# Rescheduling the deferred weight splits, the pool-weight load and the Strassen-style gate operand builds into the attention phase

A Trainium2 kernel in Tile, reviewed for correctness before it was run.

## The reference

~~~python
import jax, jax.numpy as jnp
from jax import lax
import numpy as np
D_MODEL = 1024
BATCH = 1
SEQ = 1024
DEPTH = 1
EPS = 1e-6
POOL_WINDOWS = (2, 4, 8, 16)
N_POOL_GROUPS = len(POOL_WINDOWS)
POOL_WIDTH = D_MODEL // 2
POOL_GC = POOL_WIDTH // N_POOL_GROUPS
HEAD_DIM = 64
N_Q_HEADS = (D_MODEL // 2) // HEAD_DIM
N_KV_HEADS = 2
GROUP = N_Q_HEADS // N_KV_HEADS
ATTN_WIDTH = N_Q_HEADS * HEAD_DIM
KV_WIDTH = N_KV_HEADS * HEAD_DIM
WINDOW = 128
BLOCK = 128
NEG_INF = -1e30
ROPE_THETA = 500000.0
ROT_DIM = HEAD_DIM // 4
N_BRANCHES = 2
GATE_WIDTH = N_BRANCHES * D_MODEL
IN_SPLITS = (POOL_WIDTH, POOL_WIDTH + ATTN_WIDTH, POOL_WIDTH + ATTN_WIDTH + KV_WIDTH,
             POOL_WIDTH + ATTN_WIDTH + 2 * KV_WIDTH)
IN_WIDTH = POOL_WIDTH + ATTN_WIDTH + 2 * KV_WIDTH + GATE_WIDTH
D_FF = 4 * D_MODEL
kernel_name = "hybrid_pool_swa_sink_gated_block"
def _rmsnorm(x, g):
    xf = x.astype(jnp.float32)
    r = lax.rsqrt(jnp.mean(xf * xf, axis=-1, keepdims=True) + EPS)
    return (xf * r * g.astype(jnp.float32)).astype(x.dtype)
def _partial_rotary(t, cos, sin):
    half = ROT_DIM // 2
    t1 = t[..., :half]
    t2 = t[..., half:ROT_DIM]
    c = cos[None, :, None, :].astype(t.dtype)
    s = sin[None, :, None, :].astype(t.dtype)
    return jnp.concatenate([t1 * c - t2 * s, t2 * c + t1 * s, t[..., ROT_DIM:]], axis=-1)
def _multiscale_pool(u, w_pool, pool_scale):
    B, S, _ = u.shape
    uf = u.astype(jnp.float32)
    cs = jnp.pad(jnp.cumsum(uf, axis=1), ((0, 0), (1, 0), (0, 0)))
    t = jnp.arange(S)
    pooled = []
    for gi, w in enumerate(POOL_WINDOWS):
        c = cs[..., gi * POOL_GC:(gi + 1) * POOL_GC]
        upper = c[:, 1:]
        lower = jnp.pad(c[:, :S + 1 - w], ((0, 0), (w - 1, 0), (0, 0)))
        count = jnp.minimum(t + 1, w).astype(jnp.float32)[None, :, None]
        pooled.append((upper - lower) / count)
    pooled = jnp.stack(pooled, axis=2)
    diff = (pooled - uf.reshape(B, S, N_POOL_GROUPS, POOL_GC)).astype(u.dtype)
    mixed = jnp.einsum('bsgc,gcd->bsgd', diff, w_pool)
    return mixed.reshape(B, S, POOL_WIDTH) * pool_scale
def _sliding_window_sink_attention(q, k, v, sinks):
    B, S = q.shape[0], q.shape[1]
    nb = S // BLOCK
    qb = q.reshape(B, nb, BLOCK, N_KV_HEADS, GROUP, HEAD_DIM)
    def with_prev(t):
        tb = t.reshape(B, nb, BLOCK, N_KV_HEADS, HEAD_DIM)
        prev = jnp.pad(tb[:, :-1], ((0, 0), (1, 0), (0, 0), (0, 0), (0, 0)))
        return jnp.concatenate([prev, tb], axis=2)
    kk = with_prev(k)
    vv = with_prev(v)
    scale = HEAD_DIM ** -0.5
    s = jnp.einsum('bnqhgd,bnkhd->bnhgqk', qb, kk).astype(jnp.float32) * scale
    qi = jnp.arange(BLOCK)[:, None]
    kj = jnp.arange(2 * BLOCK)[None, :]
    rel = qi + BLOCK - kj
    band = (rel >= 0) & (rel < WINDOW)
    has_prev = (jnp.arange(nb) > 0)[:, None, None] | (kj >= BLOCK)[None]
    valid = band[None] & has_prev
    s = jnp.where(valid[None, :, None, None], s, NEG_INF)
    sink = jnp.broadcast_to(sinks.astype(jnp.float32).reshape(1, 1, N_KV_HEADS, GROUP, 1, 1),
                            s.shape[:-1] + (1,))
    p = jax.nn.softmax(jnp.concatenate([s, sink], axis=-1), axis=-1)[..., :-1]
    o = jnp.einsum('bnhgqk,bnkhd->bnqhgd', p.astype(v.dtype), vv)
    return o.reshape(B, S, ATTN_WIDTH)
def setup_inputs(seed: int = 0) -> dict:
    key = jax.random.key(seed)
    ks = jax.random.split(key, 16)
    nrm = jax.random.normal
    f32 = jnp.float32
    def gain(k):
        return 1.0 + 0.1 * nrm(k, (DEPTH, D_MODEL), f32)
    return {
        "x": nrm(ks[0], (BATCH, SEQ, D_MODEL), f32),
        "g_mix_pre": gain(ks[1]),
        "w_in": nrm(ks[2], (DEPTH, D_MODEL, IN_WIDTH), f32) * D_MODEL ** -0.5,
        "b_in": 0.02 * nrm(ks[3], (DEPTH, IN_WIDTH), f32),
        "w_pool": nrm(ks[4], (DEPTH, N_POOL_GROUPS, POOL_GC, POOL_GC), f32) * POOL_GC ** -0.5,
        "pool_scale": 1.0 + 0.1 * nrm(ks[5], (DEPTH, POOL_WIDTH), f32),
        "attn_sinks": 0.5 * nrm(ks[6], (DEPTH, N_Q_HEADS), f32),
        "w_branch_pool": nrm(ks[7], (DEPTH, POOL_WIDTH, D_MODEL), f32) * POOL_WIDTH ** -0.5,
        "w_branch_attn": nrm(ks[8], (DEPTH, ATTN_WIDTH, D_MODEL), f32) * ATTN_WIDTH ** -0.5,
        "w_out": nrm(ks[9], (DEPTH, D_MODEL, D_MODEL), f32) * D_MODEL ** -0.5,
        "g_mix_post": gain(ks[10]),
        "g_mlp_pre": gain(ks[11]),
        "w_up": nrm(ks[12], (DEPTH, D_MODEL, D_FF), f32) * D_MODEL ** -0.5,
        "w_down": nrm(ks[13], (DEPTH, D_FF, D_MODEL), f32) * D_FF ** -0.5,
        "g_mlp_post": gain(ks[14]),
    }
def reference(x, g_mix_pre, w_in, b_in, w_pool, pool_scale, attn_sinks, w_branch_pool,
              w_branch_attn, w_out, g_mix_post, g_mlp_pre, w_up, w_down, g_mlp_post):
    B, S, _ = x.shape
    pos = jnp.arange(S, dtype=jnp.float32)
    inv_freq = ROPE_THETA ** (-jnp.arange(0, ROT_DIM, 2, dtype=jnp.float32) / ROT_DIM)
    ang = pos[:, None] * inv_freq[None, :]
    cos, sin = jnp.cos(ang), jnp.sin(ang)
    for l in range(DEPTH):
        h = _rmsnorm(x, g_mix_pre[l])
        proj = jnp.einsum('bsd,de->bse', h, w_in[l]) + b_in[l]
        u_pool, q, k, v, gates = jnp.split(proj, IN_SPLITS, axis=-1)
        y_pool = _multiscale_pool(u_pool, w_pool[l], pool_scale[l])
        q = _partial_rotary(q.reshape(B, S, N_Q_HEADS, HEAD_DIM), cos, sin)
        k = _partial_rotary(k.reshape(B, S, N_KV_HEADS, HEAD_DIM), cos, sin)
        v = v.reshape(B, S, N_KV_HEADS, HEAD_DIM)
        y_attn = _sliding_window_sink_attention(
            q.reshape(B, S, N_KV_HEADS, GROUP, HEAD_DIM), k, v, attn_sinks[l])
        g = jax.nn.sigmoid(gates.astype(jnp.float32)).astype(x.dtype)
        g_pool, g_attn = g[..., :D_MODEL], g[..., D_MODEL:]
        merged = (g_pool * jnp.einsum('bsc,cd->bsd', y_pool, w_branch_pool[l])
                  + g_attn * jnp.einsum('bsc,cd->bsd', y_attn, w_branch_attn[l]))
        mix = jnp.einsum('bsd,de->bse', merged, w_out[l])
        x = x + _rmsnorm(mix, g_mix_post[l])
        h2 = _rmsnorm(x, g_mlp_pre[l])
        ff = jnp.einsum('bsf,fd->bsd',
                        jnp.square(jax.nn.relu(jnp.einsum('bsd,df->bsf', h2, w_up[l]))), w_down[l])
        x = x + _rmsnorm(ff, g_mlp_post[l])
    return x
_drawn_inputs = setup_inputs
def setup_inputs(seed=0):
    import zlib
    import numpy as np
    out = dict(_drawn_inputs(seed))
    spreads = {}
    factors = {'b_in': 3.3, 'attn_sinks': 8.0}
    for name, (base, spread) in spreads.items():
        noise = np.random.default_rng([zlib.crc32(name.encode()), seed]).standard_normal(out[name].shape)
        drawn = base * np.exp(spread * noise) if base else spread * noise
        out[name] = __import__('jax').numpy.asarray(drawn.astype(out[name].dtype))
    for name, factor in factors.items():
        out[name] = (out[name] * factor).astype(out[name].dtype)
    return out
~~~

## The kernel before

This version passed the check below.

Parts that the change does not touch are left out, as marked.

~~~python
import numpy as np
from contextlib import ExitStack
import concourse.bass as bass
import concourse.tile as tile
from concourse import mybir
from concourse._compat import with_exitstack
F32 = mybir.dt.float32
F32R = mybir.dt.float32r
AF = mybir.ActivationFunctionType
ALU = mybir.AluOpType
AX = mybir.AxisListType
P = 128
S = 1024
D = 1024
NT = S // P
NK = D // P
EPS = 1e-6
NEG = -1e30
WINDOWS = (2, 4, 8, 16)
NH = 8
HD = 64
ROT = 16
THETA = 500000.0
F = 4096
NF = F // P
HEAD_ORDER = (0, 4, 1, 5, 2, 6, 3, 7)
PASSES = ((0, 0), (0, 1), (1, 0))
C_ID = 0
C_MASK = C_ID + P
C_COS = C_MASK + 2 * P
C_SIN = C_COS + NT * 8
C_CNT = C_SIN + NT * 8
C_N = C_CNT + 16
V_G = 0
V_BU = V_G + 8
V_BG = V_BU + 4
V_PS = V_BG + 16
V_ONE = V_PS + 4
V_N = V_ONE + 1
@with_exitstack
def block_kernel(ctx: ExitStack, tc, xt, x, consts, vecs, sinks, b_qkv, g_post, g_mlp, g_mlp_post,
# ... lines 42 to 44 left out
    cp = ctx.enter_context(tc.tile_pool(name="cp", bufs=1))
    bcp = ctx.enter_context(tc.tile_pool(name="bcp", bufs=2))
    st = ctx.enter_context(tc.tile_pool(name="st", bufs=3))
    wp = ctx.enter_context(tc.tile_pool(name="wp", bufs=6))
    sp = ctx.enter_context(tc.tile_pool(name="sp", bufs=3))
    psa_pool = tc.tile_pool(name="psa", bufs=1, space=bass.MemoryType.PSUM)
# ... lines 51 to 56 left out
    def stage(shape):
        return st.tile([P] + shape, F32, tag="st", name=nm("st"))
    def wslot(shape):
        return wp.tile([P] + shape, F32R, tag="wh", name=nm("wh"))
    yp_pool = tc.tile_pool(name="yy", bufs=4, side="right")
    yy = yp_pool.__enter__()
    ga_ = ctx.enter_context(tc.tile_pool(name="ga", bufs=6))
    ap_pool = tc.tile_pool(name="ap", bufs=1)
    ap_ = ap_pool.__enter__()
    def at(tag, bufs, shape, dt=F32):
        return ap_.tile([P] + shape, dt, tag=tag, name=nm(tag), bufs=bufs)
    def bank(tag, shape=None):
        return psum["pool"].tile([P] + (shape or [512]), F32, tag=tag, name=nm(tag), bufs=psum["bufs"][tag])
    def small(n=8, tag="sm"):
        return sp.tile([P, n], F32, tag=tag, name=nm(tag))
    def flat(t):
        return t.rearrange("p a b -> p (a b)")
    def f32(ap):
        return ap.bitcast(F32)
    def split(hi, lo, src, eng=dve, first=None):
        if first is None:
            act.copy(hi, src)
# ... lines 79 to 96 left out
    ROOT_D = D ** -0.5
# ... lines 98 to 116 left out
    cst = cp.tile([P, C_N], F32, name="cst")
    vec = cp.tile([P, V_N], F32, name="vec")
    snk = cp.tile([P, NH], F32, name="snk")
    nsnk = cp.tile([P, NH], F32, name="nsnk")
    r1 = cp.tile([P, NT], F32, name="r1")
    eps = cp.tile([P, 1], F32, name="eps")
    dve.memset(eps, EPS)
    pad = sp.tile([P, 32], F32, name="pad", bufs=1)
# ... lines 125 to 131 left out
    def bcast(src, n):
        t = bcp.tile([P, 1024], F32, tag="bc", name=nm("bc"))
        nc.sync.dma_start(t[:, :n], src.unsqueeze(0).broadcast_to([P, n]))
        return t
    xpool = tc.tile_pool(name="xp", bufs=16, side="right", reuse_waits="tile")
# ... lines 137 to 152 left out
    bq = {0: bq01[:, 0, :], 1: bq01[:, 1, :], 2: bank("mm"), 3: bank("mm")}
    bkv = {0: bank("at", [2, 256]), 2: bank("at", [2, 256])}
    bss = bank("at", [NT])
    sq = at("qkv", 3, [S])
    ones = vec[:, V_ONE:V_ONE + 1]
    for k in range(NK):
        xs = at("s4", 4, [S])
        ws = stage([768])
        if k < 2:
            nc.sync.dma_start(xs[:, :512], xt[k][:, :512])
            nc.sync.dma_start(ws, w_qkv[k])
            nc.sync.dma_start(xs[:, 512:], xt[k][:, 512:])
        else:
            nc.sync.dma_start(xs, xt[k])
            nc.sync.dma_start(ws, w_qkv[k])
        halves_ = [xp.tile([P, 2, 512], F32R, tag="x", name=nm("x")) for _ in range(2)]
        gk = vec[:, V_G + k:V_G + k + 1]
        q = wslot([2, 512]) if k < 6 else ga_.tile([P, 2, 512], F32R, tag="ga", name=nm("wq"))
        if k % 2 == 0:
            wkv.append(ga_.tile([P, 2, 2, 256], F32R, tag="ga", name=nm("wkv")))
        kv = wkv[-1]
        for th, t in enumerate(halves_):
            c = slice(th * 512, (th + 1) * 512)
            act.activation(t[:, 0, :], xs[:, c], AF.Identity, scale=gk)
            dve.scalar_tensor_tensor(t[:, 1, :], xs[:, c], gk, f32(t[:, 0, :]), ALU.mult, ALU.subtract)
            if th == 0:
                split(q[:, 0, :], q[:, 1, :], ws[:, :512])
                split(kv[:, 0, k % 2, :], kv[:, 1, k % 2, :], ws[:, 512:])
        if k == 0:
            act.activation(sq, xs, AF.Square)
        else:
            act.activation(xs, xs, AF.Square)
            (pool if k < NK - 1 else dve).tensor_tensor(sq, sq, xs, ALU.add)
        xs_.append(halves_)
        wq.append(q)
        for n in range(4):
            mm_q(n, k, bq[n])
# ... lines 190 to 198 left out
    act.activation(warm, r1[:, :1], AF.Exp)
    khi = at("khi", 1, [S], F32R)
    klo = at("klo", 1, [S], F32R)
    vs, dvs = {}, {}
    y = [[None, None], [None, None]]
    for th in range(2):
        for kh in range(2):
            y[th][kh] = yy.tile([P, 2, 512], F32, tag="y", name=nm("y"))
    qts = {}
    tfs = {}
    def pre_qkv(n):
        tf = y[1][n - 2].rearrange("p a b -> p (a b)") if n in (2, 3) else at("qkv", 3, [1024])
        tfs[n] = tf
        t = tf[:, :768].rearrange("p (h d) -> p h d", d=HD)
# ... lines 213 to 219 left out
        b = sp.tile([P, 10, 2, 8], F32, tag="rb", name=nm("rb"), bufs=1)
        eng = pool if n else dve
        eng.tensor_tensor(a, rot, c, ALU.mult)
        eng.tensor_tensor(b, rot, s, ALU.mult)
        eng.tensor_tensor(rot[:, :, 0, :], a[:, :, 0, :], b[:, :, 1, :], ALU.subtract)
        eng.tensor_tensor(rot[:, :, 1, :], a[:, :, 1, :], b[:, :, 0, :], ALU.add)
    vfs = {}
    def split_v(src, tag, bufs):
        t = at(tag, bufs, [2, 3, HD], F32R)
        pool.memset(f32(t[:, :, 1, :]), 0.0)
        split(t[:, 0, ::2, :], t[:, 1, ::2, :], src, pool, pool)
        return t.rearrange("p l a d -> p l (a d)")
    def post_qkv(n):
        tf = tfs.pop(n)
        t = tf[:, :768].rearrange("p (h d) -> p h d", d=HD)
        if n:
            bt, bk = bank("at"), bank("at")
        else:
            b = bank("sc", [2, 512])
# ... lines 239 to 241 left out
        pe.transpose(bk[:, :P], tf[:, 512:640], ident)
        qt = at("qt", 2, [2, 512], F32R)
        split(qt[:, 0, :], qt[:, 1, :], bt)
        ks = slice(n * P, (n + 1) * P)
        split(khi[:, ks], klo[:, ks], bk[:, :P])
        qts[n] = qt
        vf = at("vf", 3, [2, HD])
        pool.tensor_copy(vf, t[:, 10:12, :])
        vfs[n] = vf
        vs[n] = split_v(vf, "v", 4)
        if n:
            dv = at("df", 1, [2, HD])
            pool.tensor_tensor(dv, vf, vfs.pop(n - 1), ALU.subtract)
            dvs[n] = split_v(dv, "dv", 3)
    scores = {}
    SCALE = HD ** -0.5
    def wide(ap):
        return ap.unsqueeze(1).unsqueeze(1).broadcast_to([P, 2, 2, P])
    def score(n, g):
        qt = qts[n]
        k0 = max(n - 1, 0) * P
        nk = 2 * P if n else P
        if g == 0:
            scores[n] = at("s8", 3, [2, 4, P])
        s4 = scores[n][:, :, 2 * g:2 * g + 2, :]
        sb = bank("sc", [2, 2, 256])
        for i in range(2):
            m = 2 * g + i
            for j, (qx, kx) in enumerate(((0, klo), (1, khi), (0, khi))):
                for kv in range(2):
                    r = slice(kv * HD, (kv + 1) * HD)
                    pe.matmul(sb[:, kv, i, :nk], qt[r, qx, m * P:(m + 1) * P], kx[r, k0:k0 + nk],
                              start=j == 0, stop=j == 2)
        act.copy(s4, sb[:, :, :, nk - P:nk])
        prev[n, g] = s4, sb[:, :, :, :P] if n else wide(neg)
    prev, soft = {}, {}
    def score_prev(n, g):
        s4, other = prev.pop((n, g))
        dve.copy_predicated(s4, wide(from_prev), other)
    def softmax_max(n):
        s8 = scores[n].rearrange("p a b k -> p (a b) k")
        nmx, es, den = (sp.tile([P, NH], F32, tag=t, name=nm(t)) for t in ("nmx", "es", "den"))
# ... lines 284 to 287 left out
    def softmax_exp(n, heads):
# ... lines 289 to 291 left out
        for h in heads:
            act.activation(s8[:, h], s8[:, h], AF.Exp, scale=SCALE, bias=nmx[:, h:h + 1], accum_out=den[:, h:h + 1])
    def softmax_scale(n):
        s8, nmx, es, den = soft.pop(n)
        dve.tensor_tensor(den, den, es, ALU.add)
        dve.reciprocal(den, den)
        dve.tensor_tensor(s8, s8, den.unsqueeze(2).broadcast_to([P, NH, P]), ALU.mult)
    probs = {}
    def attend_t(n):
        s8 = scores.pop(n)
        pt = [at("s4", 4, [NH, P], F32R) for _ in range(2)]
        for kv in range(2):
            b = bank("at", [4, P])
            for m in range(4):
                pe.transpose(b[:, m], s8[:, kv, m], ident)
            split(*(t[:, 4 * kv:4 * kv + 4] for t in pt), b)
        probs[n] = pt, None
    def attend_own(n):
        if n:
            pt = probs[n][0]
            pc = [at("s4", 4, [NH, P], F32R) for _ in range(2)]
            for t, s in zip(pc, pt):
                dve.tensor_tensor(t, f32(s), own_t.unsqueeze(1).broadcast_to([P, NH, P]), ALU.mult)
            probs[n] = pt, pc
    def attend_v(n):
        pt, pc = probs.pop(n)
        yb = bank("at", [4, P])
        mms = [(v, p, kv, j) for v, p in (((vs[n - 1], pt), (dvs[n], pc)) if n else ((vs[0], pt),))
               for j in ((0, 0), (1, 0), (0, 1)) for kv in range(2)]
# ... lines 321 to 326 left out
    rb = bcp.tile([P, 1024], F32, tag="bc", name="rb_all")
    def make_rb():
        for th in range(2):
# ... lines 330 to 333 left out
            act.copy(rb[:, th * 512:(th + 1) * 512], b)
    def load_w(src, shape):
        ws = stage(shape)
        nc.sync.dma_start(ws, src)
        hi, lo = wslot(shape), wslot(shape)
        split(hi, lo, ws)
        return hi, lo
    def mm_fm(bs, whi, wlo, rhs, nk):
        for k in range(nk):
# ... lines 343 to 345 left out
            for th in range(2):
                pe.matmul(bs[th], wlo[:, k, :], rhs(k, 0, th), start=False, stop=k == nk - 1)
    def xr(k, hl, th):
        return xs_[k][th][:, hl, :]
    OPERAND = {1: "B11", 2: "B21", 3: "B22", 4: "T4", 5: "T1", 6: "T2", 7: "T3"}
    class Pairs:
        def __init__(self, src, big, result, close_first, close0, close1):
            self.src, self.big, self.result = src, big, result
            self.close_first, self.close0, self.close1 = close_first, close0, close1
            self.X = {n: [None] * 4 for n in OPERAND.values()}
            self.raw, self.w, self.sums, self.f0, self.b1 = {}, {}, {}, {}, {}
        def load(self, f, t=None):
            t = stage([NK, P]) if t is None else t
            nc.sync.dma_start(t, self.src[f])
            self.raw[f] = t
        def operand(self, p, i):
            r0, r1_ = self.raw[2 * p], self.raw.get(2 * p + 1)
            if i in (5, 6, 3):
                if p not in self.sums:
                    self.sums[p] = ga_.tile([P, 2, 4, P], F32, tag="ga", name=nm("ws"))
                    dve.tensor_tensor(self.sums[p][:, 0], r1_[:, :4], r1_[:, 4:], ALU.add)
                src, s2 = self.sums[p][:, 0], self.sums[p][:, 1]
                if i == 6:
                    dve.tensor_tensor(s2, src, r0[:, :4], ALU.subtract)
                    src = s2
                elif i == 3:
                    src = r0[:, 4:]
                    dve.tensor_tensor(src, src, s2, ALU.subtract)
            elif i == 7:
                src = r0[:, :4]
                dve.tensor_tensor(src, r0[:, :4], r1_[:, :4], ALU.subtract)
            else:
                src = r0[:, :4] if i == 1 else r0[:, 4:] if i == 2 else r1_[:, 4:]
            t = self.big([2, 4, P]) if i in (5, 6, 7) and p else wslot([2, 4, P])
            split(t[:, 0], t[:, 1], src)
            self.w[p, i] = t
        def prepare(self, p):
# ... lines 383 to 385 left out
        def mm(self, b, p, i, kts=range(4), after=False):
            w, xo = self.w[p, i], self.X[OPERAND[i]]
            for kt in kts:
                for j, (wh, xh) in enumerate(PASSES):
                    pe.matmul(b, w[:, wh, kt, :], xo[kt][:, xh, :], start=not after and kt == 0 and j == 0,
                              stop=kt == 3 and j == 2, skip_group_check=after)
        def m1(self, p, b, f=None):
            self.b1[p] = b
            self.mm(b, p, 1)
            self.f0[p] = self.result() if f is None else f
            act.copy(self.f0[p][:, 512:], b)
        def m2(self, p):
            b = self.b1.pop(p)
            self.mm(b, p, 2, after=True)
            self.close_first(self.f0[p][:, :512], b)
        def rest(self, p, f1, b6, b7, b5, done=(), then=None, b4=None):
            f0 = self.f0.pop(p)
            u2 = f0[:, 512:]
            if 6 not in done:
                self.mm(b6, p, 6)
            dve.tensor_tensor(u2, u2, b6, ALU.add)
            if p in self.b1:
                self.f0[p] = f0
                self.m2(p)
            if 7 not in done:
                self.mm(b7, p, 7)
            v7 = f1[:, 512:] if b4 is None else f1[:, :512]
            dve.tensor_tensor(v7, u2, b7, ALU.add)
            if then:
                then()
            self.mm(b5, p, 5)
            dve.tensor_tensor(f1[:, 512:], v7, b5, ALU.add)
            if b4 is None:
                self.mm(b7, p, 4, after=True)
                dve.tensor_tensor(f1[:, :512], u2, b7, ALU.add)
            else:
                self.mm(b4, p, 4)
                dve.tensor_tensor(v7, v7, b4, ALU.add)
            self.close1(2 * p + 1, f1)
            self.mm(b5, p, 3, after=True)
            dve.tensor_tensor(u2, u2, b5, ALU.add)
            self.close0(2 * p, f0)
    wu, wb = {}, {}
    late = []
    def flush_late():
        while late:
            late.pop(0)()
    def ar(shape):
        return ga_.tile([P] + shape, F32R, tag="ga", name=nm("ar"))
    def load_u(gi):
        ws = stage([NK, P])
        nc.sync.dma_start(ws, w_u[gi])
        def parts():
            wu[gi] = wslot([NK, P]), wslot([NK, P])
            split(*wu[gi], ws)
        late.append(parts)
    def load_wb(gi):
        ws = stage([D])
        nc.sync.dma_start(ws, w_bp[gi])
        def parts():
            hi, lo = wb[gi] = wslot([D]), wslot([D])
            sc = vec[:, V_PS + gi:V_PS + gi + 1]
            act.activation(hi, ws, AF.Identity, scale=sc)
            dve.scalar_tensor_tensor(lo, ws, sc, f32(hi), ALU.mult, ALU.subtract)
        late.append(parts)
    def u_item(gi):
        whi, wlo = wu.pop(gi)
        u = ga_.tile([P, S], F32, tag="ga", name=nm("u"))
        for th in range(2):
            sl = slice(th * 512, (th + 1) * 512)
            b = bank("mm")
            mms = [(k, xh, 0) for k in range(NK) for xh in range(2)] + [(k, 0, 1) for k in range(NK)]
            for j, (k, xh, h) in enumerate(mms):
                pe.matmul(b, (whi, wlo)[h][:, k, :], xr(k, xh, th), start=j == 0, stop=j == len(mms) - 1)
                if j % 2:
                    yield 2 * 0.227
            dve.tensor_tensor(u[:, sl], b, rb[:, sl], ALU.mult)
        if gi < 2:
            nc.sync.dma_start(u_dram[gi], u)
        else:
            us[gi] = u
    def wb_item(gi):
        whi, wlo = wb.pop(gi)
        wt = ga_.tile([P, D], F32, tag="ga", name=nm("wt"))
        bs = [bank("mm"), bank("mm")]
        for dj, b in enumerate(bs):
            sl = slice(dj * 512, (dj + 1) * 512)
            for j, (ph, w) in enumerate(((0, whi), (1, whi), (0, wlo))):
                pe.matmul(b, wpt[:, ph, gi, :], w[:, sl], start=j == 0, stop=j == 2)
            yield 3 * 0.227
        def out():
            for dj, b in enumerate(bs):
                act.copy(wt[:, dj * 512:(dj + 1) * 512], b)
            nc.sync.dma_start(wbp_dram[:, :, gi, :].rearrange("m c n -> c m n"), wt.rearrange("c (m n) -> c m n", n=P))
        late.append(out)
    us = {}
    items = [(load, item, gi) for gi in (3, 2, 1, 0) for load, item in ((load_u, u_item), (load_wb, wb_item))]
    def others():
        for n in range(4, NT):
            flush_late()
            bq[n] = bank("mm")
            for k in range(NK):
                mm_q(n, k, bq[n])
                yield 3 * 0.227
            if n == NT - 1:
                load_u(3)
                flush_late()
            bkv[n] = bank("at" if n == 4 else "mm", [1, 256])
            for k in range(NK):
                mm_kv(n, k)
                yield 3 * 0.12
            if n == 4:
                late.append(lambda: pre_qkv(4))
            else:
                pre_qkv(n)
        loaded = 1
        for j, (_, item, gi) in enumerate(items):
            flush_late()
            while loaded < min(j + 3 - j % 2, len(items)):
                load, _, gl = items[loaded]
                load(gl)
                loaded += 1
            yield from item(gi)
    stream = others()
    owed = [0.0]
    def fill(t):
        owed[0] += t
        while owed[0] > 0:
            c = next(stream, None)
            if c is None:
                owed[0] = 0.0
                return
            owed[0] -= c
    def pool_in(gi, u, place):
        w = WINDOWS[gi]
        act.activation(u, u, AF.Identity, bias=vec[:, V_BU + gi:V_BU + gi + 1])
        src, step = u, 1
        while step < w:
            t = place()
            dve.tensor_tensor(t[:, step:], src[:, step:], src[:, :S - step], ALU.add)
            dve.tensor_copy(t[:, :step], src[:, :step])
            src, step = t, 2 * step
            yield
        dve.scalar_tensor_tensor(u[:, w - 1:], src[:, w - 1:], 1.0 / w, u[:, w - 1:], ALU.mult, ALU.subtract)
        dve.tensor_tensor(src[:, :w - 1], src[:, :w - 1], cst[:, C_CNT:C_CNT + w - 1], ALU.mult)
        dve.tensor_tensor(u[:, :w - 1], src[:, :w - 1], u[:, :w - 1], ALU.subtract)
        yield
    def y_place():
        return flat(yy.tile([P, 2, 512], F32, tag="y", name=nm("t")))
    def gate_first(f, b):
        dve.tensor_tensor(f, b, rb[:, :512], ALU.mult)
    def gate_close(m, f):
        act.activation(f, f, AF.Sigmoid, bias=vec[:, V_BG + m:V_BG + m + 1])
        nc.scalar.dma_start(z_dram[m], f)
    def gate_close0(m, f):
        dve.tensor_tensor(f[:, 512:], f[:, 512:], rb[:, 512:], ALU.mult)
        gate_close(m, f)
    def gate_close1(m, f):
        dve.tensor_tensor(f, f, rb, ALU.mult)
        gate_close(m, f)
    def gate_result():
        return flat(yy.tile([P, 2, 512], F32, tag="y", name=nm("z")))
    gt = Pairs(w_g, ar, gate_result, gate_first, gate_close0, gate_close1)
    LOW, HIGH = range(4), range(4, 8)
    with tc.manual_schedule(engines={mybir.EngineType.PE, mybir.EngineType.DVE, mybir.EngineType.Activation}):
        pre_qkv(0)
        pre_qkv(1)
        fill(5.4)
        post_qkv(0)
        pre_qkv(2)
        fill(2.8)
        score(0, 0)
        score_prev(0, 0)
        pre_qkv(3)
        score(0, 1)
        score_prev(0, 1)
        post_qkv(1)
        softmax_max(0)
        make_rb()
        softmax_exp(0, range(3))
        fill(3.0)
# ... lines 567 to 582 left out
        for n in range(NT):
# ... lines 584 to 591 left out
                score_prev(n + 2, 0)
            attend_own(n)
            if n + 1 < NT:
                softmax_scale(n + 1)
            flush_late()
            if n in (4, 5):
                pump(1, 3)
            elif n == 6:
                pump(1, 2)
            fill(3.8)
            if n + 2 < NT:
                score(n + 2, 1)
                score_prev(n + 2, 1)
                softmax_max(n + 2)
            if n + 3 < NT:
                post_qkv(n + 3)
            if n + 2 < NT:
                softmax_exp(n + 2, LOW)
            if n == 3:
                wps = stage([4, P])
                nc.sync.dma_start(wps, w_pool)
                wpt = bcp.tile([P, 2, 4, P], F32R, tag="bc", name="wpt")
                late.append(lambda: split(wpt[:, 0], wpt[:, 1], wps))
            if n == 4:
                pump(1, 3)
            elif n == 5:
                pump(2, 3)
                nc.sync.dma_start(u_dram[3], us.pop(3))
            elif n == 6:
                pump(2, 2)
            elif n == 7:
                pump(1, 2)
                nc.sync.dma_start(u_dram[2], us.pop(2))
                gt.prepare(0)
            fill(3.0 if n == NT - 1 else 4.4)
            attend_v(n)
            if n % 4 == 3:
                for kh in range(2):
                    nc.sync.dma_start(y_dram[n // 4 * 2 + kh], flat(y[n // 4][kh]))
        gt.prepare(1)
        fill(1e3)
        flush_late()
        gt.prepare(2)
    ap_pool.__exit__(None, None, None)
    psa_pool.__exit__(None, None, None)
    psum["pool"] = ctx.enter_context(tc.tile_pool(name="ps", bufs=4, space=bass.MemoryType.PSUM,
                                                reuse_waits="tile"))
    psum["bufs"] = {"at": 4, "mm": 4}
    gp_pool = tc.tile_pool(name="gp", bufs=17, reuse_waits="tile")
    gp = gp_pool.__enter__()
    def g32(shape):
        return gp.tile([P] + shape, F32, tag="g", name=nm("g"))
    def gr(shape):
        return gp.tile([P] + shape, F32R, tag="g", name=nm("gr"))
    for kt in range(4):
        for n, (k, th) in (("B11", (kt, 0)), ("B21", (4 + kt, 0)), ("B22", (4 + kt, 1))):
            gt.X[n][kt] = xs_[k][th]
    def build_gate(kt):
        ab = []
        for k in (kt, 4 + kt):
            t = g32([S]) if kt < 3 else ga_.tile([P, S], F32, tag="ga", name=nm("xr"))
            nc.sync.dma_start(t, xt[k])
            ab.append(t)
        act.activation(ab[0], ab[0], AF.Identity, scale=vec[:, V_G + kt:V_G + kt + 1])
        gb = vec[:, V_G + 4 + kt:V_G + 5 + kt]
        a0, a1, b0, b1 = (t[:, th * 512:(th + 1) * 512] for t in ab for th in range(2))
        dve.tensor_tensor(a0, a1, a0, ALU.subtract)
        dve.scalar_tensor_tensor(a1, b1, gb, a1, ALU.mult, ALU.subtract)
        dve.scalar_tensor_tensor(b1, b1, gb, a0, ALU.mult, ALU.subtract)
        dve.scalar_tensor_tensor(b0, b0, gb, b1, ALU.mult, ALU.subtract)
        for name, src in (("T2", b1), ("T1", a0), ("T3", a1), ("T4", b0)):
            if kt == 3:
                t = xp.tile([P, 2, 512], F32R, tag="x", name=nm(name))
            else:
                t = gr([2, 512])
            split(t[:, 0, :], t[:, 1, :], src)
            gt.X[name][kt] = t
    NG0, NHELD = 8, 5
    def first(p):
        gt.m1(p, bank("mm"), g32([S]) if 2 <= p < NHELD else None)
    def second(p):
        gt.m2(p)
        if p >= NHELD:
            nc.scalar.dma_start(z_dram[2 * p], gt.f0.pop(p))
    with tc.manual_schedule(engines={mybir.EngineType.PE}):
        first(0)
        first(1)
        build_gate(0)
        first(2)
        second(0)
        gt.prepare(3)
        first(3)
        second(1)
        gt.prepare(4)
        build_gate(1)
        first(4)
        second(2)
        gt.prepare(5)
        build_gate(2)
        first(5)
        second(3)
        gt.prepare(6)
        first(6)
        second(4)
        build_gate(3)
        gt.prepare(7)
        first(7)
        second(5)
        second(6)
        second(7)
    asp = [[None, None], [None, None]]
    def load_attn():
        for kh in range(2):
            for th in range(2):
                ws = stage([2, 512])
                nc.sync.dma_start(flat(ws), y_dram[2 * th + kh])
                hi = xp.tile([P, 2, 512], F32R, tag="x", name=nm("yahi"))
                lo = xp.tile([P, 2, 512], F32R, tag="x", name=nm("yalo"))
                split(hi, lo, ws)
                asp[th][kh] = (hi, lo)
    for p in range(8):
        if NHELD <= p + 1 < 8:
            gt.f0[p + 1] = gate_result()
            nc.sync.dma_start(gt.f0[p + 1], z_dram[2 * p + 2])
        gt.load(2 * p)
        gt.load(2 * p + 1, g32([NK, P]) if p > 2 else None)
        for i in (6, 7, 5, 4, 3) if p < NG0 else (1, 6, 2, 7, 5, 4, 3):
            gt.operand(p, i)
        tag = "at" if p % 2 == 0 else "mm"
        if p >= NG0:
            gt.m1(p, bank(tag))
        gt.rest(p, gate_result(), bank(tag), bank(tag), bank(tag), then=load_attn if p == 7 else None)
    def gate_load(m):
        t = g32([S])
        nc.sync.dma_start(t, z_dram[m])
        return t
# ... lines 728 to 735 left out
    def pool_part(gi):
        u = yy.tile([P, S], F32, tag="y", name=nm("d"))
# ... lines 738 to 741 left out
        hi = xp.tile([P, S], F32R, tag="x", name=nm("yphi"))
        lo = xp.tile([P, S], F32R, tag="x", name=nm("yplo"))
        split(hi, lo, u)
        ysp[gi] = hi, lo
    ysp, za = {}, []
    for m in range(8):
        za.append(branch(w_ba[m], lambda k, hl, th: asp[th][k // 2][hl][:, k % 2, :], gate_load(8 + m)))
        if m in (2, 3, 5, 6):
            pool_part({2: 1, 3: 0, 5: 2, 6: 3}[m])
    mg = []
    def merge(m, zp):
        mt = []
        for th in range(2):
            sl = slice(th * 512, (th + 1) * 512)
            (pool if m < 6 else dve).tensor_tensor(zp[:, sl], zp[:, sl], za[m][:, sl], ALU.add)
            t = ar([2, 512]) if th == 1 and 1 <= m <= 6 else gr([2, 512])
            split(t[:, 0, :], t[:, 1, :], zp[:, sl])
            mt.append(t)
        mg.append(mt)
    wos = []
    def load_wo(k, tile_):
        s_ = stage([D])
        nc.sync.dma_start(s_, w_o[k])
        hi, lo = tile_("wohi"), tile_("wolo")
        split(hi, lo, s_)
        wos.append((hi, lo))
    def wo_early(name):
        return yy.tile([P, D], F32R, tag="y", name=nm(name))
    for m in range(8):
        if m in (4, 6):
            load_wo(m // 2 - 2, wo_early)
        zp = branch(wbp_dram[m], lambda k, hl, th: ysp[k][hl][:, th * 512:(th + 1) * 512], gate_load(m))
        if m < 7:
            merge(m, zp)
    xpool.__exit__(None, None, None)
    xqpool = tc.tile_pool(name="xq", bufs=4, side="right", reuse_waits="tile")
    xq = xqpool.__enter__()
    opool = tc.tile_pool(name="wo", bufs=12, side="right", reuse_waits="tile")
    wo = opool.__enter__()
    for k in range(2, NK):
# ... lines 782 to 785 left out
        load_wo(k, lambda name: wo.tile([P, D], F32R, tag="wo", name=nm(name)))
    def mean_sq(src_halves, junk_halves):
        a = small(2, "sq")
        for i in range(2):
            act.activation(junk_halves[i], src_halves[i], AF.Square, scale=ROOT_D, accum_out=a[:, i:i + 1])
        b = small()[:, :1]
        dve.tensor_scalar(b, a[:, 0:1], EPS, None, ALU.add)
# ... lines 793 to 799 left out
    def out_mm(n, ks):
        th, i = n // 4, n % 4
        if n not in obs:
            tag = "at" if n in (0,) else "mm"
            obs[n] = bank(tag), bank(tag)
        for k in ks:
# ... lines 806 to 811 left out
    def out_post(n):
        bs = obs.pop(n)
        xs = stage([D])
        nc.sync.dma_start(xs, x[n])
        t = xq.tile([P, D], F32, tag="x1", name=nm("x1"))
# ... lines 817 to 829 left out
    def tr_block(th, k):
        b = bank("at", [4, P])
        for i in range(4):
            pe.transpose(b[:, i, :], hs[4 * th + i][:, k * P:(k + 1) * P], ident)
        return flat(b)
    def build_first():
        for kt in range(4):
            raw[kt] = g32([2, 512])
            for h, name in ((0, "B11"), (1, "B21")):
                b = tr_block(0, 4 * h + kt)
                t = gr([2, 512])
                split(t[:, 0, :], t[:, 1, :], b)
                act.copy(raw[kt][:, h, :], b)
                X[name][kt] = t
    def build_second(kt):
        b12, b22 = tr_block(1, kt), tr_block(1, 4 + kt)
        if kt % 2:
            tmp = stage([2, 512])
        else:
            tmp = ga_.tile([P, 2, 512], F32, tag="ga", name=nm("tt"))
        r11, r21 = raw[kt][:, 0, :], raw[kt][:, 1, :]
        t3, t2 = tmp[:, 0, :], tmp[:, 1, :]
        act.copy(t3, b12)
        dve.tensor_tensor(r11, b12, r11, ALU.subtract)
        dve.tensor_tensor(t2, b22, r11, ALU.subtract)
        dve.tensor_tensor(t3, b22, t3, ALU.subtract)
        dve.tensor_tensor(r21, r21, t2, ALU.subtract)
        for name, src in (("T2", t2), ("T1", r11), ("T3", t3), ("B22", b22), ("T4", r21)):
            if name == "B22":
                t = ar([2, 512])
            else:
                t = (yy.tile([P, 2, 512], F32R, tag="y", name=nm(name)) if kt == 0 else
                     fp.tile([P, 2, 512], F32R, tag="T", name=nm(name)))
            split(t[:, 0, :], t[:, 1, :], src)
            X[name][kt] = t
    def up_close_first(f, b):
        act.activation(f, b, AF.Relu)
    f_odd = {}
    def up_close0(m, f):
        act.activation(f[:, 512:], f[:, 512:], AF.Relu)
        act.activation(f, f, AF.Square)
        def store():
            g = f_odd.pop(m + 1)
            t = g32([2, 512])
            s4 = bcp.tile([P, 1024], F32, tag="bc", name=nm("s4"))[:, :512]
            dve.tensor_tensor(t[:, 0, :], f[:, 512:], g[:, 512:], ALU.add)
            dve.tensor_tensor(t[:, 1, :], t[:, 0, :], f[:, :512], ALU.subtract)
            dve.tensor_tensor(f[:, 512:], f[:, :512], f[:, 512:], ALU.subtract)
            dve.tensor_tensor(s4, g[:, :512], t[:, 1, :], ALU.subtract)
            fd = f_dram[m // 2]
            q = nc.sync if m < NF - 2 else nc.scalar
            q.dma_start(fd[:, 4:6, :], t)
            q.dma_start(fd[:, 0:2, :], f.rearrange("p (a b) -> p a b", b=512))
            q.dma_start(fd[:, 6, :], s4)
        stores.append(store)
    stores = []
    def flush():
        while stores:
            stores.pop()()
    def up_close1(m, f):
        act.activation(f, f, AF.Relu)
# ... lines 891 to 893 left out
    def up_big(shape):
        return xq.tile([P] + shape, F32R, tag="x1", name=nm("wx"))
    up = Pairs(w_up, up_big, lambda: g32([S]), up_close_first, up_close0, up_close1)
    X = up.X
    for ks in (range(NK - 1), range(NK - 1, NK)):
# ... lines 899 to 917 left out
    fpool = tc.tile_pool(name="fp", bufs=12, side="right", reuse_waits="tile")
    fp = fpool.__enter__()
    gfin_b = bcast(g_mlp_post, D)
    NP = NF // 2
    NF0 = 5
    A_OF = {1: 0, 7: 1, 2: 2, 4: 3, 5: 4, 6: 5, 3: 6}
    B_OF = {"B11": (0, 0), "B12": (0, 1), "B21": (1, 0), "B22": (1, 1)}
    NS = NF // 4
# ... lines 926 to 937 left out
    for p in range(4):
        up.m1(p, bank("mm"))
    def first_kt(kt):
        up.mm(b6, 0, 6, (kt,))
        up.mm(b7, 0, 7, (kt,))
    build_second(0)
    up.m2(0)
# ... lines 945 to 947 left out
    up.m2(1)
    b6, b7 = bank("at"), bank("at")
    build_second(2)
    for i in (7, 5, 4, 3):
# ... lines 952 to 960 left out
    def load_pair(p):
        up.load(2 * p)
        up.load(2 * p + 1, g32([NK, P]))
    load_pair(1)
    up.rest(0, ga_.tile([P, S], F32, tag="ga", name="f1_first"), b6, b7, bank("at"), done=(6, 7),
            b4=bank("mm"))
    for p in range(1, NP):
        first = p < NF0
        for i in (6, 7, 5, 4, 3) if first else (1, 6, 2, 7, 5, 4, 3):
            up.operand(p, i)
        tag = "at" if p % 2 == 0 else "mm"
        if p == NP - 1:
            for s_, (ft, wt) in ((0, (stage([2, 512]), stage([2, 512]))), (1, (stage([2, 512]), g32([2, 512]))),
                                 (2, (g32([2, 512]), g32([2, 512])))):
                nc.sync.dma_start(ft, f_block(A_OF[1], s_))
# ... lines 976 to 993 left out
    rpool = tc.tile_pool(name="rp", bufs=24, side="right", reuse_waits="tile")
    rp = rpool.__enter__()
    dl = ctx.enter_context(tc.tile_pool(name="dl", bufs=16, reuse_waits="tile"))
    def acc4(name):
        return [dl.tile([P, 512], F32, tag="acc", name=nm(name), bufs=16) for _ in range(4)]
    def raw_tile():
        return dl.tile([P, 2, 512], F32, tag="raw", name=nm("raw"), bufs=4)
    sq = sp.tile([P, 2, NT], F32, tag="fsq", name="fsq", bufs=1)
    rr = sp.tile([P, NT], F32, tag="frr", name="frr", bufs=1)
    junk = dl.tile([P, 512], F32, tag="junk", name="junk", bufs=1)
    res, xf = {}, {}
    def resident(name, s_):
        t = rp.tile([P, 2, 512], F32, tag="w", name=nm(name))
# ... lines 1007 to 1060 left out
    def load_x1(n):
        t = rp.tile([P, 2, 512], F32, tag="w", name=nm("xf"))
# ... lines 1063 to 1075 left out
    PRODUCTS = (1, 5, 2, 3, 6, 7, 4)
    LATE = 3
# ... lines 1078 to 1080 left out
    AHEAD = 2
# ... lines 1082 to 1181 left out
def kernel(**inputs):
# ... lines 1183 to 1186 left out
    for name, arr in _layout(inputs):
        arrays[f"in_{name}_dram"] = np.ascontiguousarray(arr)
        args.append(nc.dram_tensor(f"in_{name}_dram", arr.shape, F32, kind="ExternalInput").ap())
    x1 = nc.dram_tensor("x1_dram", (NT, P, D), F32, kind="Internal").ap()
    spill = nc.dram_tensor("spill_dram", (24, P, S), F32, kind="Internal").ap()
    wbp = nc.dram_tensor("wbp_dram", (8, P, 4, P), F32, kind="Internal").ap()
    fd = nc.dram_tensor("f_dram", (NF // 2, P, 7, 512), F32, kind="Internal").ap()
    out = nc.dram_tensor("out_0_dram", (NT, P, D), F32, kind="ExternalOutput").ap()
# ... lines 1195 to 1199 left out
~~~

## The change

The change spreads ACT and DVE work more evenly over the attention phase. Deferred work is divided into two queues, `late` and `later`, and both are drained from inside the matmul stream of `u_item` rather than before each item. The pool weights are fetched and split early, at `n == 0`. The raw x tiles for gate combinations 0 and 1 are loaded into attention slots that have gone idle, so that their operands are ready when the gate matmuls begin; the large gate operands move to the `gp` pool.

~~~diff
--- before.py
+++ after.py
@@ -425,21 +425,24 @@
             self.mm(b5, p, 3, after=True)
             dve.tensor_tensor(u2, u2, b5, ALU.add)
             self.close0(2 * p, f0)
     wu, wb = {}, {}
-    late = []
+    late, later = [], []
     def flush_late():
         while late:
             late.pop(0)()
+    def flush_later():
+        while later:
+            later.pop(0)()
     def ar(shape):
         return ga_.tile([P] + shape, F32R, tag="ga", name=nm("ar"))
     def load_u(gi):
         ws = stage([NK, P])
         nc.sync.dma_start(ws, w_u[gi])
         def parts():
             wu[gi] = wslot([NK, P]), wslot([NK, P])
             split(*wu[gi], ws)
-        late.append(parts)
+        later.append(parts)
     def load_wb(gi):
         ws = stage([D])
         nc.sync.dma_start(ws, w_bp[gi])
         def parts():
@@ -456,8 +459,10 @@
             b = bank("mm")
             mms = [(k, xh, 0) for k in range(NK) for xh in range(2)] + [(k, 0, 1) for k in range(NK)]
             for j, (k, xh, h) in enumerate(mms):
                 pe.matmul(b, (whi, wlo)[h][:, k, :], xr(k, xh, th), start=j == 0, stop=j == len(mms) - 1)
+                if j == 7:
+                    flush_late() if th == 0 else flush_later()
                 if j % 2:
                     yield 2 * 0.227
             dve.tensor_tensor(u[:, sl], b, rb[:, sl], ALU.mult)
         if gi < 2:
@@ -488,9 +493,9 @@
                 mm_q(n, k, bq[n])
                 yield 3 * 0.227
             if n == NT - 1:
                 load_u(3)
-                flush_late()
+                flush_later()
             bkv[n] = bank("at" if n == 4 else "mm", [1, 256])
             for k in range(NK):
                 mm_kv(n, k)
                 yield 3 * 0.12
@@ -499,9 +504,8 @@
             else:
                 pre_qkv(n)
         loaded = 1
         for j, (_, item, gi) in enumerate(items):
-            flush_late()
             while loaded < min(j + 3 - j % 2, len(items)):
                 load, _, gl = items[loaded]
                 load(gl)
                 loaded += 1
@@ -544,9 +548,31 @@
         dve.tensor_tensor(f, f, rb, ALU.mult)
         gate_close(m, f)
     def gate_result():
         return flat(yy.tile([P, 2, 512], F32, tag="y", name=nm("z")))
-    gt = Pairs(w_g, ar, gate_result, gate_first, gate_close0, gate_close1)
+    gt = Pairs(w_g, lambda shape: gr(shape), gate_result, gate_first, gate_close0, gate_close1)
+    raw_x = {}
+    def load_x(kt, place):
+        for k in (kt, 4 + kt):
+            t = place()
+            nc.sync.dma_start(t, xt[k])
+            raw_x.setdefault(kt, []).append(t)
+    def build_gate(kt, place):
+        ab = raw_x.pop(kt)
+        act.activation(ab[0], ab[0], AF.Identity, scale=vec[:, V_G + kt:V_G + kt + 1])
+        gb = vec[:, V_G + 4 + kt:V_G + 5 + kt]
+        a0, a1, b0, b1 = (t[:, th * 512:(th + 1) * 512] for t in ab for th in range(2))
+        dve.tensor_tensor(a0, a1, a0, ALU.subtract)
+        dve.scalar_tensor_tensor(a1, b1, gb, a1, ALU.mult, ALU.subtract)
+        dve.scalar_tensor_tensor(b1, b1, gb, a0, ALU.mult, ALU.subtract)
+        dve.scalar_tensor_tensor(b0, b0, gb, b1, ALU.mult, ALU.subtract)
+        for name, src in (("T2", b1), ("T1", a0), ("T3", a1), ("T4", b0)):
+            t = place()
+            split(t[:, 0, :], t[:, 1, :], src)
+            gt.X[name][kt] = t
+    for kt in range(4):
+        for n, (k, th) in (("B11", (kt, 0)), ("B21", (4 + kt, 0)), ("B22", (4 + kt, 1))):
+            gt.X[n][kt] = xs_[k][th]
     LOW, HIGH = range(4), range(4, 8)
     with tc.manual_schedule(engines={mybir.EngineType.PE, mybir.EngineType.DVE, mybir.EngineType.Activation}):
         pre_qkv(0)
         pre_qkv(1)
@@ -606,9 +632,9 @@
             if n + 3 < NT:
                 post_qkv(n + 3)
             if n + 2 < NT:
                 softmax_exp(n + 2, LOW)
-            if n == 3:
+            if n == 0:
                 wps = stage([4, P])
                 nc.sync.dma_start(wps, w_pool)
                 wpt = bcp.tile([P, 2, 4, P], F32R, tag="bc", name="wpt")
                 late.append(lambda: split(wpt[:, 0], wpt[:, 1], wps))
@@ -618,8 +644,10 @@
                 pump(2, 3)
                 nc.sync.dma_start(u_dram[3], us.pop(3))
             elif n == 6:
                 pump(2, 2)
+                load_x(0, lambda: at("qkv", 3, [S]))
+                load_x(1, lambda: at("qt", 2, [S]))
             elif n == 7:
                 pump(1, 2)
                 nc.sync.dma_start(u_dram[2], us.pop(2))
                 gt.prepare(0)
@@ -630,9 +658,11 @@
                     nc.sync.dma_start(y_dram[n // 4 * 2 + kh], flat(y[n // 4][kh]))
         gt.prepare(1)
         fill(1e3)
         flush_late()
+        build_gate(0, lambda: xp.tile([P, 2, 512], F32R, tag="x", name=nm("T")))
         gt.prepare(2)
+        build_gate(1, lambda: ar([2, 512]))
     ap_pool.__exit__(None, None, None)
     psa_pool.__exit__(None, None, None)
     psum["pool"] = ctx.enter_context(tc.tile_pool(name="ps", bufs=4, space=bass.MemoryType.PSUM,
                                                 reuse_waits="tile"))
@@ -642,31 +672,8 @@
     def g32(shape):
         return gp.tile([P] + shape, F32, tag="g", name=nm("g"))
     def gr(shape):
         return gp.tile([P] + shape, F32R, tag="g", name=nm("gr"))
-    for kt in range(4):
-        for n, (k, th) in (("B11", (kt, 0)), ("B21", (4 + kt, 0)), ("B22", (4 + kt, 1))):
-            gt.X[n][kt] = xs_[k][th]
-    def build_gate(kt):
-        ab = []
-        for k in (kt, 4 + kt):
-            t = g32([S]) if kt < 3 else ga_.tile([P, S], F32, tag="ga", name=nm("xr"))
-            nc.sync.dma_start(t, xt[k])
-            ab.append(t)
-        act.activation(ab[0], ab[0], AF.Identity, scale=vec[:, V_G + kt:V_G + kt + 1])
-        gb = vec[:, V_G + 4 + kt:V_G + 5 + kt]
-        a0, a1, b0, b1 = (t[:, th * 512:(th + 1) * 512] for t in ab for th in range(2))
-        dve.tensor_tensor(a0, a1, a0, ALU.subtract)
-        dve.scalar_tensor_tensor(a1, b1, gb, a1, ALU.mult, ALU.subtract)
-        dve.scalar_tensor_tensor(b1, b1, gb, a0, ALU.mult, ALU.subtract)
-        dve.scalar_tensor_tensor(b0, b0, gb, b1, ALU.mult, ALU.subtract)
-        for name, src in (("T2", b1), ("T1", a0), ("T3", a1), ("T4", b0)):
-            if kt == 3:
-                t = xp.tile([P, 2, 512], F32R, tag="x", name=nm(name))
-            else:
-                t = gr([2, 512])
-            split(t[:, 0, :], t[:, 1, :], src)
-            gt.X[name][kt] = t
     NG0, NHELD = 8, 5
     def first(p):
         gt.m1(p, bank("mm"), g32([S]) if 2 <= p < NHELD else None)
     def second(p):
@@ -675,26 +682,26 @@
             nc.scalar.dma_start(z_dram[2 * p], gt.f0.pop(p))
     with tc.manual_schedule(engines={mybir.EngineType.PE}):
         first(0)
         first(1)
-        build_gate(0)
         first(2)
         second(0)
         gt.prepare(3)
         first(3)
         second(1)
         gt.prepare(4)
-        build_gate(1)
         first(4)
         second(2)
         gt.prepare(5)
-        build_gate(2)
+        load_x(2, lambda: g32([S]))
+        load_x(3, lambda: g32([S]))
+        build_gate(2, lambda: gr([2, 512]))
         first(5)
         second(3)
         gt.prepare(6)
         first(6)
         second(4)
-        build_gate(3)
+        build_gate(3, lambda: gr([2, 512]))
         gt.prepare(7)
         first(7)
         second(5)
         second(6)
~~~

## The check

The check is the build for the chip, then a run in the instruction-level simulator with its race detector on. The run must end, and the outputs must be finite and agree with the reference within bounds. The ways it can end:

A. it passes
B. a data race: two accesses to the same memory (SBUF, PSUM or DRAM) that nothing orders, a PSUM bank conflict among them
C. a semaphore race: a wait that different increments can meet, or an increment or clear that is not ordered with a wait and can change what the wait sees
D. deadlock or hang: instructions wait on each other for ever, whether the build finds the cycle, the simulator stops, or the run times out
E. NaN or inf turns up in an output or on the way
F. wrong values: finite, but they differ from the reference by more than the check allows
G. a read of memory that was never written or still holds another tile's data, or an access out of bounds
H. the build refuses the kernel: no space, an operand or instruction that the hardware rules do not allow, or a check of the builder such as low-precision accumulation
I. the chip stops the program with an error

## The review, before the run

**Queues.** `load_wb(3)` and `load_u(2)` run before `u_item(3)`.
- The wb parts are flushed at `j == 7` of `th == 0`, and the u parts at `j == 7` of `th == 1`.
- Each `wb.pop(gi)` and `wu.pop(gi)` therefore finds its entry, for gi 3 down to 0.
- The last `out` is drained by `flush_late()` after `fill(1e3)`. No unwritten read arises here.

**x tiles in attention slots.** Both `load_x` calls run at `n == 6`.
- `post_qkv(7)` runs at n = 4, so the `qkv` tiles are free.
- `score(7, 1)` runs at n = 5, so both `qt` slots are free.
- Shapes match at 4 KiB per partition, and `ap_pool` closes only after `build_gate(1)`.

**`xp`.** All 16 slots hold `xs_`. `gt.X` keeps `xs_[0..3][0]` and `xs_[4..7][0..1]`. The four `xs_[0..3][1]` tiles are free after `u_item(0)`, which matches the four tiles of `build_gate(0)`.

**`ga` and `gp`.** Four of the six `ga` slots go to `build_gate(1)`, leaving two for `sums`. `gp` peaks near 15 or 16 of 17: eight T tiles, three held results, one raw tile and three big operands. The lambda over `gr` is first called after `gr` exists, because `prepare` should only build operands 1 and 2.

**Numerics.** The formulas of `build_gate` are unchanged.

**`bcp`, two slots under tag `bc` (least trusted).** Three tiles pass through this tag in the attention phase.
- `rb_all` is live until the gates end.
- `wpt` is the second.
- The third is almost certainly the broadcast of `b_qkv`. `bcast(src, n)` slices `t[:, :n]`, and the only vector shorter than D passed to it is the 768-wide `b_qkv`. Tokens lie on partitions in `pre_qkv`, so the bias must be broadcast.

`wpt` can therefore get a slot only when the bias is released, after `pre_qkv(7)`.

Stream position: blocks 4 to 7 cost 8·0.681 + 8·0.36 = 8.33 each, so `pre_qkv(7)` comes at about 33.3.
- Visible fills before the loop give 5.4 + 2.8 + 3.0 = 11.2, and each trip but the last adds 8.2.
- Old place, `n == 3`: 39.6, past 33.3, so the bias was already dead.
- New place, `n == 0`: 15.0. The split is flushed when `others` starts block 6, or at the latest by `flush_late()` in trip 1, near 19.4.
- Fills in omitted lines would need to add about 14 to change this. That would exhaust the stream, about 82 long, before the loop ends.

Under `manual_schedule`, PE, DVE and ACT keep program order. ACT's `act.copy(hi, src)` into `wpt` waits for the bias slot. DVE's subtract for `lo` waits for that copy. `pre_qkv(6)` and `pre_qkv(7)`, the last bias readers, stand behind that subtract on DVE. This is a closed cycle, and the build should report it.

**Second doubt, `mm` banks.** `wb_item` holds two banks until `out()` copies them on ACT. The removed `flush_late()` used to emit `out` before the next item's first matmul. Now that matmul comes first and `out` follows at `j == 7`.
- If `mm` has two bufs and a fill ends between those points, the main loop emits a score whose `act.copy(s4, ...)` precedes `out` on ACT.
- That copy needs a PE matmul queued behind the one waiting for the bank. This is another cycle.
- Whether a fill ends there depends on the omitted fills: about 1.6 to 3 extra units would land in the windows near 45.6, 57.8 and 70.1.

Races are unlikely, since Tile generates the waits.

Chances: A 17%, B 1%, C 1%, D 73%, E 1%, F 2%, G 2%, H 3%, I 0%.

Forecast: D

## The result

The version deadlocked.

~~~text
DeadlockException: Deadlock detected!
Tile v_150_1037 (needed by I-1038, InstMemset from kernel.py::229) is waiting for a slot of tag 'v' of pool 'ap' (bufs=4); all of that tag's slots are held by v_100_704, v_125_875, v_72_525, v_83_613.
Tile dv_152_1043 (needed by I-1044, InstMemset from kernel.py::229) is waiting for a slot of tag 'dv' of pool 'ap' (bufs=3); all of that tag's slots are held by dv_102_710, dv_127_881, dv_85_619.
Tile st_169_1163 (needed by I-1164, InstDMACopy from kernel.py::440) is waiting for a slot of tag 'st' of pool 'st' (bufs=3); all of that tag's slots are held by st_128_890, st_153_1064, st_168_1161.
Tile df_183_1222 (needed by I-1223, InstTensorTensor from kernel.py::254) is waiting for a slot of tag 'df' of pool 'ap' (bufs=1); all of that tag's slots are held by df_151_1041.
Tile wpt_892 (needed by I-970, InstTensorCopy from kernel.py::78) is waiting for a slot of tag 'bc' of pool 'bcp' (bufs=2); all of that tag's slots are held by bc_53_439, rb_all_468.
Tile mm_156_1070 (needed by I-1071, InstMatmult from kernel.py::149) is waiting for a slot of tag 'mm' of pool 'psa' (bufs=3); all of that tag's slots are held by mm_116_824, mm_129_902, mm_141_989.
If the tiles on a line above must be live at the same time, raise bufs= for their tag or give some of them another tag.
  line 1202, in kernel: with tile.TileContext(nc) as tc:
~~~

## The repair

A later version passed the same check. Against the failing version:

~~~diff
--- before.py
+++ after.py
@@ -470,26 +470,26 @@
         else:
             us[gi] = u
     def wb_item(gi):
         whi, wlo = wb.pop(gi)
         wt = ga_.tile([P, D], F32, tag="ga", name=nm("wt"))
         bs = [bank("mm"), bank("mm")]
         for dj, b in enumerate(bs):
             sl = slice(dj * 512, (dj + 1) * 512)
             for j, (ph, w) in enumerate(((0, whi), (1, whi), (0, wlo))):
-                pe.matmul(b, wpt[:, ph, gi, :], w[:, sl], start=j == 0, stop=j == 2)
+                pe.matmul(b, wpts[0][:, ph, gi, :], w[:, sl], start=j == 0, stop=j == 2)
             yield 3 * 0.227
         def out():
             for dj, b in enumerate(bs):
                 act.copy(wt[:, dj * 512:(dj + 1) * 512], b)
             nc.sync.dma_start(wbp_dram[:, :, gi, :].rearrange("m c n -> c m n"), wt.rearrange("c (m n) -> c m n", n=P))
         late.append(out)
-    us = {}
+    us, wpts = {}, []
     items = [(load, item, gi) for gi in (3, 2, 1, 0) for load, item in ((load_u, u_item), (load_wb, wb_item))]
     def others():
         for n in range(4, NT):
             flush_late()
             bq[n] = bank("mm")
             for k in range(NK):
                 mm_q(n, k, bq[n])
                 yield 3 * 0.227
             if n == NT - 1:
@@ -497,18 +497,23 @@
                 flush_later()
             bkv[n] = bank("at" if n == 4 else "mm", [1, 256])
             for k in range(NK):
                 mm_kv(n, k)
                 yield 3 * 0.12
             if n == 4:
                 late.append(lambda: pre_qkv(4))
             else:
                 pre_qkv(n)
+        wps = stage([4, P])
+        nc.sync.dma_start(wps, w_pool)
+        late.append(lambda: split(wpt[:, 0], wpt[:, 1], wps))
+        wpt = bcp.tile([P, 2, 4, P], F32R, tag="bc", name="wpt")
+        wpts.append(wpt)
         loaded = 1
         for j, (_, item, gi) in enumerate(items):
             while loaded < min(j + 3 - j % 2, len(items)):
                 load, _, gl = items[loaded]
                 load(gl)
                 loaded += 1
             yield from item(gi)
     stream = others()
     owed = [0.0]
@@ -627,23 +632,18 @@
             fill(3.8)
             if n + 2 < NT:
                 score(n + 2, 1)
                 score_prev(n + 2, 1)
                 softmax_max(n + 2)
             if n + 3 < NT:
                 post_qkv(n + 3)
             if n + 2 < NT:
                 softmax_exp(n + 2, LOW)
-            if n == 0:
-                wps = stage([4, P])
-                nc.sync.dma_start(wps, w_pool)
-                wpt = bcp.tile([P, 2, 4, P], F32R, tag="bc", name="wpt")
-                late.append(lambda: split(wpt[:, 0], wpt[:, 1], wps))
             if n == 4:
                 pump(1, 3)
             elif n == 5:
                 pump(2, 3)
                 nc.sync.dma_start(u_dram[3], us.pop(3))
             elif n == 6:
                 pump(2, 2)
                 load_x(0, lambda: at("qkv", 3, [S]))
                 load_x(1, lambda: at("qt", 2, [S]))
~~~

## Which parts matter

Each of these was run through the same check:

- only the part of the repair at lines 486 to 486 (from `us = {}`) of the failing version: deadlocked, as before
- the repair without its part at lines 506 to 506 (from `loaded = 1`) of the failing version: was refused by the build ("IndexError: list index out of range /   line 649, in block_kernel: fill(3.0 if n == NT - 1 else 4.4) /   line 518, in fill: c = next(stream, None)")
- the repair without its part at lines 636 to 640 (from `if n == 0:`) of the failing version: deadlocked, as before

## Why

The fault is the move of the pool-weight block from `if n == 3:` to `if n == 0:`. It brings `wpt = bcp.tile([P, 2, 4, P], F32R, tag="bc", name="wpt")` and its deferred `split` forward by three trips. Pool `bcp` has `bufs=2`. The message names both holders of tag `bc`: `bc_53_439`, a name that, in the printed lines, only `bcast` gives, and `rb_all_468`. It also names the waiter, `wpt_892`, at I-970 from line 78, which is `act.copy(hi, src)`.

`rb` is read until the gates close. The other slot holds a broadcast vector, almost certainly `b_qkv`, whose last read would be in `pre_qkv(7)`. Those reading lines are left out.

The numbers give the code order.
- `st_128_890` and `wpt_892` are the `wps`/`wpt` pair of trip 0. `st_153_1064` followed by `mm_156_1070` matches `load_u(3)`, two `wslot` tiles, a two-instruction `split`, then `bkv[7] = bank("mm", ...)`.
- `bkv[7]` waits, so `bq[7]` already holds a bank. The `mm` holders are therefore `bq[6]` (`mm_116_824`), `bkv[6]` (`mm_129_902`) and `bq[7]` (`mm_141_989`), provided `pre_qkv` reads both banks of its block.
- `pre_qkv(6)` and the bank call for `bq[7]` adjoin in `others`, with only `flush_late()` between them. Had that call emitted I-970 and I-971, `bq[7]` would be numbered near 972. It is 989, so the split came from the loop's own flush, before `pre_qkv(6)`.

So the order is: bias tile, `rb_all`, the `wpt` split, `pre_qkv(6)`, the matmuls of `bkv[7]`, `pre_qkv(7)`. Under `manual_schedule`, PE, DVE and Activation keep that order. ACT stops at I-970 for a slot. The DVE half of the split stops behind it. `pre_qkv(6)` stands behind them, so its banks are not released, so `bkv[7]` finds all three `mm` slots taken and `pre_qkv(7)` never runs. The bias slot is never freed. The cycle is closed.

The `st` line is a consequence: the unsplit `wps` is `st_128_890`, and line 440 is the DMA of `load_u`. The `v`, `dv` and `df` lines are consequences too. The fifth `v` tile, from `post_qkv(4)`, needs a slot that `attend_v(1)`, later in code, must release.

The repair deletes the `n == 0` block and puts the load, the tile and the deferred split after the loop over blocks 4 to 7 in `others`, hence after `pre_qkv(7)` in code. At that point the bias has no later reader, so the slot wait can be met. This is a cure and not a silencing: no `bufs` changed and no check was bypassed.

The runs of parts agree. With the `n == 0` block left in, it still deadlocked. Without the new placement the build stopped with `IndexError: list index out of range`, because `wpts` stayed empty. `wpts` is only plumbing, since `wpt` is now local to `others`; its declaration alone changed nothing.

The two queues, the early `load_x` calls, the moved `build_gate` calls and the `gr` operands stand unchanged in the version that passed, so they do not deadlock on their own. Returning the block to `n == 3`, or raising `bufs` of `bc`, was not run here. The readers of `bc_53` cannot be seen directly; the place where the repair works supports the reading given.

## On a chip

The build stops, so no program reaches a chip. If the same order were emitted with semaphores it should hang, because the engines' in-order streams would hold an unsatisfiable set of waits, which the Trainium skill's page on debugging hangs lists as a cause of kernel hangs. This rests on the code's order and that page; no chip run is shown.

## The review in hindsight

The review was right in both letter and cause. The deciding step was counting the `bc` tiles of `bcp`, inferring that the second slot is the bias broadcast, and placing `pre_qkv(7)` in the fill stream at about 33.3 against about 15 for the new `n == 0`. The message names `rb_all_468` and a `bcast` tile as the holders, which fits.

One detail was left open: "The split is flushed when `others` starts block 6, or at the latest by `flush_late()` in trip 1". The numbering points to the loop's flush, with `bkv[6]` already allocated, so the stream was some five units ahead of the visible fills. The review had allowed for about 14, so its conclusion held.

The second doubt did not show up. It supposed that `mm` has two bufs; the message says three, and by the count above the held banks belong to blocks 6 and 7, not to `wb_item`.

## What to carry to other kernels

When an allocation moves earlier, list every tile that shares its tag and find each one's last reader in code order. If the new tile's first write comes before the reader that must free its slot, the engines keep program order, and that reader stands behind the write on the same engine or through a chain of dependencies and slots, the build deadlocks. For work drained through a deferred queue or a generator, place that first write by counting the stream's position. In a long deadlock message, look for the wait that existed before the others; many lines can be its consequences.
